# A change to a kernel

A Trainium2 kernel in Tile. Each change is traced through the code before it is run; then its result is given, and at the end why.

## The inputs

From the reference program:

~~~python
D_MODEL = 1024
BATCH = 1
SEQ = 256
DEPTH = 2
N_A_LAYERS = DEPTH // 2
N_B_LAYERS = DEPTH - N_A_LAYERS
N_DENSE = (DEPTH + 1) // 2
N_MOE = DEPTH // 2
RWKV_HEAD = 64
RWKV_HEADS = D_MODEL // RWKV_HEAD
DECAY_LORA = 64
AAA_LORA = 64
GATE_LORA = 160
LNX_EPS = 64e-5
ATTN_HEAD = 64
GROUP_HEADS = 8
DILATED_GROUPS = ((128, 1), (512, 4), (2048, 16))
N_GROUPS = len(DILATED_GROUPS)
Q_WIDTH = N_GROUPS * GROUP_HEADS * ATTN_HEAD
ATTN_OUT = GROUP_HEADS * ATTN_HEAD
Q_BLOCK = 128
ROPE_THETA = 10000.0
D_FF = 2816
N_EXPERTS = 8
TOP_K = 2
D_FF_EXPERT = 3584
MOE_BLOCK = 256
DEEPNORM_ALPHA = (2 * DEPTH) ** 0.25
DEEPNORM_BETA = (8 * DEPTH) ** -0.25
LN_EPS = 1e-5
SUB_MOD = DEPTH * 2 * 3 * D_MODEL
ADA_WIDTH = SUB_MOD + 2 * D_MODEL
kernel_name = 'yoco_rwkv7_dilated_attn_moe'
~~~

The reference program's inputs, by name, type and shape:

~~~text
x: float32 [1, 256, 1024]
c: float32 [1, 1024]
ada_w: float32 [1024, 14336]
ada_b: float32 [14336]
ln_g: float32 [2, 2, 1024]
ln_b: float32 [2, 2, 1024]
rw_mu: float32 [1, 6, 1024]
rw_w_rkv: float32 [1, 1024, 3072]
rw_w0: float32 [1, 1024]
rw_w1: float32 [1, 1024, 64]
rw_w2: float32 [1, 64, 1024]
rw_a0: float32 [1, 1024]
rw_a1: float32 [1, 1024, 64]
rw_a2: float32 [1, 64, 1024]
rw_g1: float32 [1, 1024, 160]
rw_g2: float32 [1, 160, 1024]
rw_k_k: float32 [1, 1024]
rw_k_a: float32 [1, 1024]
rw_r_k: float32 [1, 16, 64]
rw_lnx_g: float32 [1, 1024]
rw_lnx_b: float32 [1, 1024]
rw_w_out: float32 [1, 1024, 1024]
kv_w: float32 [1024, 3072]
attn_w_q: float32 [1, 1024, 1536]
attn_w_o: float32 [1, 512, 1024]
ffn_w_gu: float32 [1, 1024, 5632]
ffn_w_down: float32 [1, 2816, 1024]
moe_router: float32 [1, 1024, 8]
moe_w_gu: float32 [1, 8, 1024, 7168]
moe_w_down: float32 [1, 8, 3584, 1024]
~~~

## The kernel

This version passes the check below. Parts that the changes do not touch are left out, as marked.

~~~python
import math
from contextlib import ExitStack
import numpy as np
import concourse.bass as bass
import concourse.tile as tile
from concourse import mybir
from concourse._compat import with_exitstack
import concourse._compat as _compat
def _warn_once_fixed(msg, *args, **kwargs):
    pass
_compat.warn_once_per_call_stack = _warn_once_fixed
try:
# ... lines 13 to 20 left out
OP = mybir.AluOpType
AX = mybir.AxisListType
D = 1024
S = 256
# ... lines 25 to 35 left out
def _consts():
# ... lines 37 to 58 left out
    for b in range(2):
        qq = b * 128 + p
        nk = 128 * (b + 1)
        kk = np.arange(nk)[None, :]
# ... lines 63 to 72 left out
    for tt in range(2):
        sl = slice(tt * 128, tt * 128 + 128)
# ... lines 75 to 78 left out
def tile_kernel(ctx: ExitStack, tc: tile.TileContext, cst_d, att_d, x, c, ada_w, ada_b, ln_g, ln_b, mu, w_rkv,
# ... lines 80 to 82 left out
    SY = nc.sync
# ... lines 84 to 87 left out
    def ringed(key, bufs, t_):
        r = rings.setdefault(key, [])
        r.append(t_.tensor.name)
        if len(r) > bufs:
            free[t_.tensor.name] = used.get(r.pop(0), 0.0)
        return t_
    def load(t_, src):
        n = 1
        for d_ in t_.shape:
            n *= d_
        k = t_.tensor.name
        clk["DMA"] = max(clk["DMA"], free.get(k, 0.0)) + n * 4 / 360
        rdy[k] = clk["DMA"] + 2000
        SY.dma_start(t_, src)
    HAMT, LAT = 3250, 150
    ham = {"tick": 0, "n": 0, "warm": False, "col": -1}
    class Engine:
        def __init__(self, real, nm):
            self.real, self.nm = real, nm
        def cost(self, op, o, w, start):
# ... lines 108 to 125 left out
            if self.nm == "SC":
                return 55 + n * 0.82 + (0 if op == "copy" else 80)
            return {"V": 70 + n / 0.96, "GP": 60 + n * 2.2 + (70 if n < 512 else 0)}[self.nm]
        def start(self, aps, o=None):
            return max([clk[self.nm]] + [rdy.get(r.tensor.name, 0.0) for r in aps])
        def __getattr__(self, op):
            fn = getattr(self.real, op)
            def call(*a, **kw):
                o = a[0]
                start = max(clk[self.nm], free.get(o.tensor.name, 0.0))
                aps = [r for r in list(a[1:]) + list(kw.values()) if isinstance(r, bass.AP)]
# ... lines 137 to 146 left out
    V, SC, GP, PE = Engine(nc.vector, "V"), Engine(nc.scalar, "SC"), Engine(nc.gpsimd, "GP"), Engine(nc.tensor, "PE")
    PSUM = bass.MemoryType.PSUM
    def dbg(name, ap):
        if name in _DBG:
            SY.dma_start(_DBG[name], ap)
    cp = ctx.enter_context(tc.tile_pool(name="cp", bufs=1))
    mm_pool = ctx.enter_context(tc.tile_pool(name="mm", bufs=4, space=PSUM))
    ps_stack = ExitStack()
    ps_pool = [ps_stack.enter_context(tc.tile_pool(name="ps", bufs=1, space=PSUM))]
    ps_lane, one_bank = [0], [False]
    whl = ctx.enter_context(tc.tile_pool(name="whl", bufs=2))
    adap = ctx.enter_context(tc.tile_pool(name="adap", bufs=1))
    def mmt():
        return ringed("mm", 4, mm_pool.tile([128, 512], F32, name="mmb"))
    def pst(shape=(128, 512), dt=F32):
        if one_bank[0]:
            return ringed("mm", 4, mm_pool.tile(list(shape), dt, name="mmb"))
        if len(ps_pool) == 1:
            ps_lane[0] = (ps_lane[0] + 1) % 4
            return ps_pool[0].tile(list(shape), dt, name="psb", tag=f"psb{ps_lane[0]}")
        return ringed("ps", 4, ps_pool[1].tile(list(shape), dt, name="psb"))
    rw_stack = ExitStack()
    rawr = rw_stack.enter_context(tc.tile_pool(name="rawr", bufs=4))
    raw_pools = [rawr] * 4
    whl_pools = [whl] * 2
    seq = {"raw": 0, "whl": 0}
    def rawt(kk, n):
        seq["raw"] += 1
        return ringed("raw", len(raw_pools),
                      raw_pools[seq["raw"] % len(raw_pools)].tile([128, kk, n], F32, name="raw", tag="raw"))
    def dbg_x(name, t):
        if name in _DBG:
            SY.dma_start(_DBG[name][0, t * 128:(t + 1) * 128], xres[:, t])
# ... lines 180 to 184 left out
    lmT = {b: cst[:, 448 + 64 * i:512 + 64 * i] for i, b in enumerate((2, 4, 8, 16))}
# ... lines 186 to 191 left out
    SY.dma_start(pp_rows[0:8], c.rearrange("b (r p) -> (b r) p", p=128))
    SY.dma_start(pp_rows[8:56], mu.rearrange("l i (r p) -> (l i r) p", p=128))
    SY.dma_start(pp_rows[56:88], ln_g.rearrange("l j (r p) -> (l j r) p", p=128))
    SY.dma_start(pp_rows[88:120], ln_b.rearrange("l j (r p) -> (l j r) p", p=128))
    SY.dma_start(cst, cst_d)
    ones = cp.tile([128, 128], F32, name="ones")
    GP.memset(ones, 1.0)
    identr = cp.tile([128, 128], F32R, name="identr")
    V.tensor_copy(identr, ident)
    ps = pst((128, 120))
# ... lines 202 to 206 left out
    muT = pp[:, 8:56].rearrange("p (i r) -> p i r", r=8)
    lngT = pp[:, 56:88].rearrange("p (l r) -> p l r", r=8)
    lnbT = pp[:, 88:120].rearrange("p (l r) -> p l r", r=8)
    mods = {}
    def ada_end(idx, acc):
        ps = pst((128, 256))
# ... lines 213 to 217 left out
        SC.copy(row, ps)
        yield PE, row
        ps = pst((128, 2, 128))
# ... lines 221 to 223 left out
        o = cp.tile([128, 8], F32, name=f"mod{idx}")
        V.tensor_scalar(o.rearrange("p (g j) -> p g j", j=2), ps.rearrange("p j (g x) -> p g j x", x=32)[:, :, :, 0],
                        0.0 if idx in (0, 3, 6, 9, 12) else 1.0, None, op0=OP.add)
        mods[idx] = o
    def ada_begin(idx, acc=None):
        if acc is None:
            acc = adap.tile([128, D], F32, name="acc", bufs=1)
        GP.memset(acc, 0.0)
        SY.dma_start(acc[0:1], ada_b[idx * D:(idx + 1) * D].rearrange("(o n) -> o n", o=1))
        return acc
    def ada_task(idx, acc=None):
        acc = ada_begin(idx, acc)
        q = 0
        while q < 8:
            n = 1 if len(ps_pool) == 1 else 2
            rw = rawt(n, D)
            load(rw, ada_w[q * 128:(q + n) * 128, idx * D:(idx + 1) * D].rearrange("(k p) n -> p k n", p=128))
            for kk in range(n):
                col = cs_act[:, q:q + 1]
                if q in bg_pool:
                    SC.activation(rw[:, kk], rw[:, kk], AF.Copy, scale=col)
                    GP.tensor_tensor(acc, acc, rw[:, kk], op=OP.add)
                else:
                    V.scalar_tensor_tensor(acc, rw[:, kk], col, acc, op0=OP.mult, op1=OP.add)
                q += 1
                yield
        for _ in ada_end(idx, acc):
            pass
        yield
    def ada_lane(idx):
# ... lines 254 to 260 stand in the diff
                    yield SC, rw
                    SC.activation(rw[:, 0, csl], rw[:, 0, csl], AF.Copy, scale=cs_act[:, q:q + 1])
                for hf in range(2):
# ... lines 264 to 269 stand in the diff
    bg_pool = set()
    def bg_add(*idx):
        bg.extend(ada_task(i) for i in idx)
    def bg_step(n=1):
        while n > 0 and bg:
            try:
                next(bg[0])
                n -= 1
            except StopIteration:
                bg.pop(0)
    def bg_until(idx):
        while idx not in mods:
            bg_step()
    def bcast_mod(idx, pool):
        bg_until(idx)
        o = pool.tile([128, D], F32, name="gate1", bufs=1)
        for hf in range(2):
            ps = pst()
            for i in range(4):
                k = hf * 4 + i
                PE.matmul(ps[:, i * 128:(i + 1) * 128], mods[idx][:, k:k + 1].to_broadcast([128, 128]), ident,
                          start=True, stop=True)
            SC.copy(o[:, hf * 512:(hf + 1) * 512], ps)
# ... lines 293 to 297 left out
        V.tensor_scalar(i, v.bitcast(I32), 1, None, op0=OP.logical_shift_right)
# ... lines 299 to 305 left out
    def rsqrt_g(pool, v, shape, nm, out):
# ... lines 307 to 309 left out
        V.tensor_scalar(i, v.bitcast(I32), 1, None, op0=OP.logical_shift_right)
# ... lines 311 to 317 left out
        out.append(y)
    def round_robin(makers, lanes, others=(), until=None):
        todo, act, others = list(makers), {}, list(others)
        while todo or act or others:
            for lane in range(lanes):
                if lane not in act and todo:
                    act[lane] = todo.pop(0)(lane)
            for lane in list(act):
                if next(act[lane], "end") == "end":
                    del act[lane]
            for g in list(others):
                if next(g, "end") == "end":
                    others.remove(g)
    cnt = [0]
    def split(raw, kk, n, every=0):
        seq["whl"] += 1
        pool = whl_pools[seq["whl"] % len(whl_pools)]
        hi = ringed("whi", len(whl_pools), pool.tile([128, kk, n], F32R, name="whi", tag="whi"))
        lo = ringed("wlo", len(whl_pools), pool.tile([128, kk, n], F32R, name="wlo", tag="wlo"))
        SC.copy(hi, raw)
        cnt[0] += 1
        e = GP if every and cnt[0] % every == 0 else V
        e.tensor_tensor(lo, raw, hi.bitcast(F32), op=OP.subtract)
        return hi, lo
    def mm3(ps, lh, ll, rh, rl, start, stop):
        PE.matmul(ps, lh, rh, start=start, stop=False)
        PE.matmul(ps, lh, rl, start=False, stop=False)
        PE.matmul(ps, ll, rh, start=False, stop=stop)
    def bcast_row(t, src):
        SY.dma_start(t, bass.AP(tensor=src.tensor, offset=src.offset, ap=[[0, 128], [1, t.shape[1]]]))
    def hl_sink(hi, lo):
        def sink(t, hf, tmp):
            sl = slice(t * 128, (t + 1) * 128)
            SC.copy(hi[:, hf * 4:hf * 4 + 4, sl], tmp)
            V.tensor_tensor(lo[:, hf * 4:hf * 4 + 4, sl], tmp, hi[:, hf * 4:hf * 4 + 4, sl].bitcast(F32),
                            op=OP.subtract)
        return sink
    def wstream(w, K, n0, n):
        step = 4 if n <= 512 else 2
        for kq in range(K // (128 * step)):
            rw = rawt(step, n)
            load(rw, w[kq * 128 * step:(kq + 1) * 128 * step, n0:n0 + n].rearrange("(k p) n -> p k n", p=128))
            sub = 1 if n > 512 else 2
            for s0 in range(0, step, sub):
                hi, lo = split(rw[:, s0:s0 + sub], sub, n)
                if s0 == 0 and (n <= 512 or kq % 2 == 0):
                    bg_step(2)
                for s in range(sub):
                    yield kq * step + s0 + s, hi[:, s], lo[:, s]
    def proj2(xh, xl, w, K, n0, n, first=False, mid=()):
        pss = [mmt() for _ in range(2)]
        nk = K // 128
        def mm(t, k, hi, lo):
            sl = slice(t * 128, (t + 1) * 128)
            mm3(pss[t][:, :n], xh[:, k, sl], xl[:, k, sl], hi, lo, k == 0, k == nk - 1)
        kept = []
        for k, hi, lo in wstream(w, K, n0, n):
            mm(0, k, hi, lo)
            if first:
                kept.append((k, hi, lo))
            else:
                mm(1, k, hi, lo)
            if k == 3:
                while mid:
                    mid.pop(0)()
        for x_ in kept:
            mm(1, *x_)
        return pss
    def proj_wide(xh, xl, w, K, last=4, stream=None, mid=()):
        pss = [[mmt() for _ in range(2)] for _ in range(2)]
        nk = K // 128
        def mm(t, k, hi, lo):
            sl = slice(t * 128, (t + 1) * 128)
            for hf in range(2):
                csl = slice(hf * 512, (hf + 1) * 512)
                mm3(pss[t][hf], xh[:, k, sl], xl[:, k, sl], hi[:, csl], lo[:, csl], k == 0, k == nk - 1)
        kept = []
        for k, hi, lo in stream or wstream(w, K, 0, D):
            if k == 2:
                while mid:
                    mid.pop(0)()
            mm(0, k, hi, lo)
            if k >= nk - last:
                kept.append((k, hi, lo))
            else:
                mm(1, k, hi, lo)
        for x_ in kept:
            mm(1, *x_)
        return pss
    up = rw_stack.enter_context(tc.tile_pool(name="up", bufs=2))
    a_stack = ExitStack()
    ap_ = a_stack.enter_context(tc.tile_pool(name="ap", bufs=1))
    hT = ap_.tile([128, 8, S], F32, name="hT")
    xxT = ap_.tile([128, 8, S], F32, name="xxT")
    bg.extend((ada_task(0), ada_task(1, xxT.rearrange("p k s -> p (k s)")[:, 0:D])))
    bg_step(12)
    xload = [up.tile([128, D], F32, name=f"xload{t}", tag=f"ksb{t}", bufs=1) for t in range(2)]
    for t in range(2):
        load(xload[t], x[0, t * 128:(t + 1) * 128])
    for t in range(2):
        for hf in range(2):
            ps = pst((128, 4, 128))
            for i in range(4):
                k = hf * 4 + i
                PE.transpose(ps[:, i], xload[t][:, k * 128:(k + 1) * 128], ident)
            SC.copy(hT[:, hf * 4:hf * 4 + 4, t * 128:(t + 1) * 128], ps)
    bg_until(1)
    sh0, sc0 = mods[0], mods[1]
    def modulate(k):
        V.tensor_scalar(hT[:, k], hT[:, k], sc0[:, k:k + 1], sh0[:, k:k + 1], op0=OP.mult, op1=OP.add)
# ... lines 428 to 519 stand in the diff
    yg = []
    def row_tiles(c_):
        csl = slice(c_ * 256, (c_ + 1) * 256)
        o = []
        for nm, src, n in (("kk", k_k[0], 1), ("ka", k_a[0], 1), ("rk", r_k.rearrange("l h n -> l (h n)")[0], 1),
                           ("lg", lnx_g[0], 2), ("lb", lnx_b[0], 2)):
            o.append(up.tile([128, 256], F32, name=f"row_{nm}", bufs=n))
            bcast_row(o[-1], src[csl])
        return o
    def h4(ap):
        return ap.rearrange("p (h n) -> p h n", n=64)
    def halves(fn):
        fn(slice(0, 64), 0)
        fn(slice(64, 128), 1)
    def bc4(ap, sl=slice(0, 128)):
        return ap[sl].unsqueeze(1).to_broadcast([sl.stop - sl.start, 4, 64])
    def rep(ap):
# ... lines 537 to 542 stand in the diff
        k_ = ksb[t][:, csl]
        if t == 0:
            rows[c_] = row_tiles(c_)
        bkk, bka, brk, blg, blb = rows[c_]
        def lt(nm, tag, shape=(128, 256)):
            return ringed((lane, tag), 1, up.tile(list(shape), F32, name=f"{nm}_{i}", tag=f"L{lane}{tag}", bufs=1))
        def lps(shape):
            return ringed(("ps", lane), 1, ps_pool[0].tile(list(shape), F32, name="psb", tag=f"psb{lane}"))
        def l4(nm, tag):
            return lt(nm, tag, (128, 4, 64))
        def mm64(ps, lh, rh):
            for h in range(4):
                for ch in range(2):
                    sl = slice(ch * 64, ch * 64 + 64)
                    PE.matmul(ps[sl, h], lh(sl, ch, h), rh(sl, ch, h), start=True, stop=True)
        def newton(v, nm):
            i_ = lt(nm + "i", "n0", (128, 4)).bitcast(I32)
            y = lt(nm + "y", "n1", (128, 4))
            a = lt(nm + "a", "n2", (128, 4))
            yield V, v
            V.tensor_scalar(i_, v.bitcast(I32), 1, None, op0=OP.logical_shift_right)
            yield V, i_
# ... lines 565 to 575 left out
        yield PE, lw, la, w2t
        z = lps((128, 2, 256))
        PE.matmul(z[:, 0], lw[0:65, tsl], w2t[0:65, csl], start=True, stop=True)
        PE.matmul(z[:, 1], la[:, tsl], a2t[:, csl], start=True, stop=True)
        kQ = lt("kQ", "t34", (128, 2, 256))
        kkr = kQ[:, 0]
        yield GP, k_
        GP.tensor_tensor(kkr, k_, bkk, op=OP.mult)
        yield SC, z
        sg = lt("sg", "t0")
        SC.activation(sg, z[:, 0], AF.Tanh, scale=0.5)
        ta = lt("ta", "t1")
        SC.activation(ta, z[:, 1], AF.Tanh, scale=0.5)
        yield PE, sg
        cs = lps((128, 256))
        PE.matmul(cs, triI, sg, start=True, stop=True)
# ... lines 592 to 596 left out
        SC.activation(P, cs, AF.Exp, scale=-0.5 * KAPPA, bias=biasP)
        yield V, cs
        V.tensor_tensor(sg, cs, sg, op=OP.subtract)
        yield SC, cs
        Q = kQ[:, 1]
        SC.activation(Q, cs, AF.Exp, scale=0.5 * KAPPA, bias=biasQ)
        yield V, k2
        V.scalar_tensor_tensor(k2, k2, 2.0, k_, op0=OP.add, op1=OP.mult)
        yield SC, sg
        SC.activation(sg, sg, AF.Exp, scale=-0.5 * KAPPA, bias=biasE)
# ... lines 607 to 616 left out
        V.reduce_sum(ss, h4(sq), axis=AX.X)
        yield SC, pcp
        PC = lt("PC", "s1", (128, 2, 2))
        SC.copy(PC, pcp)
        yield V, ss
        V.tensor_scalar(ss, ss, 1e-24, None, op0=OP.max)
        rn = yield from newton(ss, "rn")
        yield V, rn
        V.tensor_tensor(h4(kkr), h4(kkr), rep(rn), op=OP.mult)
# ... lines 626 to 629 left out
        V.tensor_tensor(kkr, kkr, Q, op=OP.mult)
        yield lambda: (c_, t) in rsb
        r_ = rsb[c_, t]
        R = P
        yield V, r_, P
        V.tensor_tensor(R, r_, P, op=OP.mult)
        yield GP, r_
        rk = lt("rk", "t5")
        GP.tensor_tensor(rk, r_, brk, op=OP.mult)
        done[0, c_] = done.get((0, c_), 0) + 1
        yield PE, A, R
        ART = lt("ART", "ART", (128, 2, 2, 2, 64))
        ps = lps((128, 2, 2, 2, 64))
        for src, a in ((A, 0), (R, 1)):
            for p in range(2):
                PE.transpose(ps[:, a, p].rearrange("q c t -> q (c t)"), src[:, p * 128:(p + 1) * 128], ident)
        yield V, kkr
        BKn = lt("BKn", "BKn", (128, 2, 256))
        halves(lambda sl, ch: V.scalar_tensor_tensor(BKn[sl, ch], ta[sl], 1.0, kkr[sl], op0=OP.add, op1=OP.mult))
# ... lines 649 to 652 left out
        for a in range(2):
            SC.copy(ART[:, :, :, a, :], ps[:, a])
        yield PE, BKn
        BKT = lt("BKT", "BS", (128, 2, 2, 128))
        ps = lps((128, 2, 2, 128))
# ... lines 658 to 661 left out
        SC.copy(BKT, ps)
        SM = lt("SM", "SM", (128, 2, 4, 128))
        for par in range(2):
            sl = slice(par * 64, par * 64 + 64)
            yield PE, BKT, ART
            ps = lps((128, 2, 2, 128))
            for ch in range(2):
                for pr in range(2):
                    PE.matmul(ps[:, ch, pr], BKT[sl, pr, ch, :], ART[sl, pr, ch].rearrange("q a t -> q (a t)"),
                              start=True, stop=True)
            for ch in range(2):
                yield V, ps
                V.tensor_tensor(SM[:, ch, par::2, :], ps[:, ch], smask.unsqueeze(1).to_broadcast([128, 2, 128]),
                                op=OP.mult)
        yield GP, k2, rk
        GP.tensor_tensor(rk, rk, k2, op=OP.mult)
# ... lines 678 to 689 left out
        V.tensor_tensor(E, SMA, bc4(lmT1), op=OP.mult)
        yield V, E
        V.tensor_tensor(E, E, bc4(i64), op=OP.add)
        yield V, E
        T = tr32(E)
        for b in (2, 4, 8, 16):
            Nb = l4("Nb", "t1")
            yield GP, SMA
            GP.tensor_tensor(Nb, SMA, bc4(lmT[b]), op=OP.mult)
            yield PE, Nb, T
            ps = lps((128, 4, 64))
            mm64(ps, lambda sl, ch, h: Nb[sl, h], lambda sl, ch, h: T[sl, h])
            yield SC, ps
            halves(lambda sl, ch: SC.copy(X[sl, :, ch * 64:ch * 64 + 64], ps[sl]))
# ... lines 704 to 713 left out
        ps = lps((128, 4, 32))
        for ch in range(2):
            s0, s1 = slice(ch * 64, ch * 64 + 32), slice(ch * 64 + 32, ch * 64 + 64)
            for h in range(4):
                PE.matmul(ps[s1, h], SM[s0, ch, h, 32:64], T[s0, h, 0:32], start=True, stop=True,
                          tile_position=(ch * 64, ch * 64 + 32))
        yield SC, ps
        for ch in range(2):
            s1 = slice(ch * 64 + 32, ch * 64 + 64)
            SC.copy(X[s1, :, 0:32], ps[s1])
        yield PE, X
        ps = lps((128, 4, 32))
# ... lines 726 to 736 left out
        V.reduce_sum(bon, h4(rk), axis=AX.X)
        V.tensor_scalar(bon, bon, 0.5, None, op0=OP.mult)
        yield lambda: (c_, t) in vsb
        v_ = vsb[c_, t]
        yield SC, v_
        SV = lt("SV", "BS", (128, 2, 256))
        SC.copy(SV[64:128, 0], v_[0:64])
        SC.copy(SV[0:64, 1], v_[64:128])
        yield GP,
        GP.memset(SV[0:64, 0], 0.0)
        GP.memset(SV[64:128, 1], 0.0)
        U = l4("U", "t0")
        Y = l4("Y", "t5")
        for ch in range(2):
            sl = slice(ch * 64, ch * 64 + 64)
            yield lambda: ST_n.get(c_, 0) >= t * 2 + ch
            st = ST.get(c_)
            for par in range(2):
# ... lines 755 to 757 left out
                for pr in range(2):
                    h = pr * 2 + par
                    PE.matmul(ps[sl, pr], SM[:, ch, h, 0:64], SV[:, ch, h * 64:(h + 1) * 64], start=True,
                              stop=st is None)
                    if st is not None:
                        PE.matmul(ps[sl, pr], ART[hs, pr, ch, 0], st[hs, pr], start=False, stop=True)
                yield SC, ps
                SC.copy(U[sl, par::2], ps[sl])
            yield PE, U
            ps = lps((128, 4, 64))
            for h in range(4):
                PE.matmul(ps[sl, h], E[sl, h], U[sl, h], start=True, stop=True)
            yield SC, ps
            SC.copy(h4(SV[sl, ch]), ps[sl])
            if not (t == 1 and ch == 1):
# ... lines 773 to 779 left out
                sn = up.tile([128, 2, 64], F32, name=f"ST{c_ % 2}_{ch}", bufs=1)
                pcb = PC[:, :, ch:ch + 1].to_broadcast([128, 2, 64])
                if st is None:
# ... lines 783 to 787 left out
                ST[c_] = sn
                ST_n[c_] = t * 2 + ch + 1
            for par in range(2):
# ... lines 791 to 793 left out
                for pr in range(2):
                    h = pr * 2 + par
                    PE.matmul(ps[sl, pr], SM[:, ch, h, 64:128], SV[:, ch, h * 64:(h + 1) * 64], start=True,
                              stop=st is None)
                    if st is not None:
                        PE.matmul(ps[sl, pr], ART[hs, pr, ch, 1], st[hs, pr], start=False, stop=True)
                yield SC, ps
                SC.copy(Y[sl, par::2], ps[sl])
        yield GP, v_, bon
        GP.tensor_tensor(h4(v_), h4(v_), rep(bon), op=OP.mult)
        yield GP, v_
        GP.tensor_tensor(v_, v_, blb, op=OP.add)
        yield V, Y
        sm = lt("ysum", "s0", (128, 4))
        V.reduce_sum(sm, Y, axis=AX.X)
        yield V, sm
        V.tensor_scalar(sm, sm, -1.0 / 64.0, None, op0=OP.mult)
        yield V, sm
        V.tensor_tensor(Y, Y, rep(sm), op=OP.add)
        yield SC, Y
        yf = Y.rearrange("p h n -> p (h n)")
        sq = lt("ysq", "t1")
        SC.activation(sq, yf, AF.Square)
        yield V, sq
        ss = lt("yss", "s0", (128, 4))
        V.reduce_sum(ss, h4(sq), axis=AX.X)
        yield V, ss
        V.tensor_scalar(ss, ss, 1.0 / 64.0, LNX_EPS, op0=OP.mult, op1=OP.add)
        rn = yield from newton(ss, "yn")
        yield V, rn
        V.tensor_tensor(Y, Y, rep(rn), op=OP.mult)
        yield GP, Y
        GP.tensor_tensor(yf, yf, blg, op=OP.mult)
        yield V, yf, v_
        V.tensor_tensor(yf, yf, v_, op=OP.add)
# ... lines 829 to 835 stand in the diff
        yield lambda: yg
        yield PE, yf
        ps = lps((128, 2, 128))
        for p in range(2):
            PE.transpose(ps[:, p], yf[:, p * 128:(p + 1) * 128], ident)
        yield SC, ps
        SC.copy(yg[0][:, ksl, tsl], ps)
        yield V, ps, yg[0]
# ... lines 844 to 878 stand in the diff
                    yield SC, ps[t]
# ... lines 880 to 885 stand in the diff
        yg.append(ap_.tile([128, 8, S], F32R, name="ygl", tag="xxT"))
# ... lines 887 to 898 stand in the diff
                tsl = slice(t * 128, (t + 1) * 128)
# ... lines 900 to 920 stand in the diff
                if need[0] is PE:
                    tick, f = divmod(at, 3413)
                    warm = ham["warm"] if tick == ham["tick"] else tick == ham["tick"] + 1 and ham["n"] >= HAMT
                    behind = f / 3413 * PACE - (ham["n"] if tick == ham["tick"] else 0)
                    if not warm:
                        at -= (order >= 100) * COLDB
                    elif behind > 0:
                        at -= (order >= 100) * BEHB
                    else:
                        at += (order >= 100) * AHEADB
                if order == 103:
                    at += ADAB
                if best is None or (at, order) < best[0]:
                    best = ((at, order), k_)
            for k_ in [k_ for k_, v in tasks.items() if v[2] is None]:
                del tasks[k_]
                best = None if best and best[1] == k_ else best
# ... lines 938 to 954 stand in the diff
    a_stack.close()
    rw_stack.close()
    ps_stack.close()
    ps_pool.append(ctx.enter_context(tc.tile_pool(name="ps2", bufs=4, space=PSUM)))
    pn = ctx.enter_context(tc.tile_pool(name="pn", bufs=1))
    raw2 = ctx.enter_context(tc.tile_pool(name="raw2", bufs=5))
    raw_pools[:] = [raw2] * 5
    rings.pop("raw")
    whl2 = ctx.enter_context(tc.tile_pool(name="whl2", bufs=2))
    whl_pools.extend([whl2] * 2)
    xres = pn.tile([128, 2, D], F32, name="xres")
    SY.dma_start(xres, x[0].rearrange("(t p) d -> p t d", p=128))
    def ln_rows(l, j):
        gb = pn.tile([128, D], F32, name="lngb")
        bcast_row(gb, ln_g[l, j])
        bb = pn.tile([128, D], F32, name="lnbb")
        bcast_row(bb, ln_b[l, j])
        return gb, bb
    def mod_ab(ln, sc, sh, nm):
        A = pn.tile([128, 8], F32, name=nm + "A")
        V.tensor_tensor(A, lngT[:, ln], sc, op=OP.mult)
        B = pn.tile([128, 8], F32, name=nm + "B")
        V.tensor_tensor(B, lnbT[:, ln], sc, op=OP.mult)
        V.tensor_tensor(B, B, sh, op=OP.add)
        return A, B
    def post_norm_t(t, yps, gate1, gb, bb, mods, final=None):
        u = pn.tile([128, D], F32, name="u", bufs=2)
        st = pn.tile([128, 2, 6], F32, name="bnst", bufs=2)
        for hf in range(2):
            csl = slice(hf * 512, (hf + 1) * 512)
            V.tensor_tensor(u[:, csl], yps[hf], gate1[:, csl], op=OP.mult)
            V.scalar_tensor_tensor(u[:, csl], xres[:, t, csl], ALPHA, u[:, csl], op0=OP.mult, op1=OP.add)
            V.bn_stats(st[:, hf], u[:, csl])
# ... lines 988 to 992 left out
        rs = rsqrt(pn, ve, [128, 1], "ln")
        nm = pn.tile([128, 1], F32, name="bnnm", bufs=2)
        V.scalar_tensor_tensor(nm, mv[:, 0:1], -1.0, rs, op0=OP.mult, op1=OP.mult)
        SC.activation(u, u, AF.Identity, scale=rs, bias=nm)
        yield
        if mods:
            for hf in range(2):
                ps = pst((128, 4, 128))
# ... lines 1001 to 1003 left out
                for A, B, sink in mods:
# ... lines 1005 to 1011 left out
        eng = V if final else GP
        eng.tensor_tensor(u, u, gb, op=OP.mult)
        eng.tensor_tensor(xres[:, t], u, bb, op=OP.add)
        if final:
            final(t)
    def post_norm(yps, *a, **kw):
        for t in range(2):
            for _ in post_norm_t(t, yps[t], *a, **kw):
                pass
    bg_pool.intersection_update((1, 3, 5, 7))
    fstk = ExitStack()
    fp = fstk.enter_context(tc.tile_pool(name="fp", bufs=1))
# ... lines 1024 to 1026 left out
    A, B = mod_ab(0, mods[4], mods[3], "m01")
    xh = fp.tile([128, 8, S], F32R, name="f_xh")
    xl = fp.tile([128, 8, S], F32R, name="f_xl")
    post_norm(ops_, gate00, gb, bb, [(A, B, hl_sink(xh, xl))])
    for t in range(2):
        dbg_x('x1', t)
    fh = fp.tile([128, DFF // 128, S], F32R, name="f_h")
    fl = fp.tile([128, DFF // 128, S], F32R, name="f_l")
    later = []
    def f_tr(t, j, nb, s_):
        ps = pst((128, 4, 128))
        for i in range(nb):
            PE.transpose(ps[:, i], s_[:, i * 128:(i + 1) * 128], ident)
        sl = slice(t * 128, (t + 1) * 128)
        SC.copy(fh[:, j * 4:j * 4 + nb, sl], ps[:, :nb])
        V.tensor_tensor(fl[:, j * 4:j * 4 + nb, sl], ps[:, :nb], fh[:, j * 4:j * 4 + nb, sl].bitcast(F32),
                        op=OP.subtract)
    for j in range(6):
        n = min(512, DFF - j * 512)
        gps = proj2(xh, xl, f_gu[0], D, j * 512, n, first=j == 0, mid=later)
        sg = []
        for t in range(2):
            s_ = fp.tile([128, 512], F32, name="f_s", bufs=4)
            SC.activation(s_[:, :n], gps[t][:, :n], AF.Silu)
            sg.append(s_)
        ups = proj2(xh, xl, f_gu[0], D, DFF + j * 512, n)
        for t in range(2):
            V.tensor_tensor(sg[t][:, :n], sg[t][:, :n], ups[t][:, :n], op=OP.mult)
            later.append(lambda t=t, j=j, nb=n // 128, s_=sg[t]: f_tr(t, j, nb, s_))
# ... lines 1056 to 1061 left out
    SY.dma_start(att, att_d)
# ... lines 1063 to 1068 left out
    Akv, Bkv = mod_ab(1, mods[13], mods[12], "mkv")
    Aq, Bq = mod_ab(1, mods[7], mods[6], "m10")
    kvh = kq.tile([128, 8, S], F32R, name="kvh")
    kvl = kq.tile([128, 8, S], F32R, name="kvl")
    qh = tpl.tile([128, 8, S], F32R, name="qh")
    ql = tpl.tile([128, 8, S], F32R, name="ql")
# ... lines 1075 to 1078 left out
    def rope_T(pss, nm):
        o = tpl.tile([128, 4, S], F32, name=nm)
        def tr(t, raf):
            ps = pst((128, 4, 128))
            for p in range(4):
                PE.transpose(ps[:, p], raf[:, p * 128:(p + 1) * 128], ident)
            SC.copy(o[:, :, t * 128:(t + 1) * 128], ps)
        for t in range(2):
            ra = tpl.tile([128, 8, 64], F32, name="ra", tag="sc_s", bufs=2)
            rb = tpl.tile([128, 8, 64], F32, name="rb")
            p8 = pss[t].rearrange("p (h n) -> p h n", n=64)
            V.tensor_tensor(ra, p8, cosb[t].unsqueeze(1).to_broadcast([128, 8, 64]), op=OP.mult)
            V.tensor_tensor(rb[:, :, 0:32], p8[:, :, 32:64],
                            sinb[t][:, 0:32].unsqueeze(1).to_broadcast([128, 8, 32]), op=OP.mult)
            V.tensor_tensor(rb[:, :, 32:64], p8[:, :, 0:32],
                            sinb[t][:, 32:64].unsqueeze(1).to_broadcast([128, 8, 32]), op=OP.mult)
# ... lines 1095 to 1145 left out
    def attn_out(b):
# ... lines 1147 to 1150 left out
        of = o_.rearrange("p h n -> p (h n)")
        ps = pst((128, 4, 128))
        for p in range(4):
            PE.transpose(ps[:, p], of[:, p * 128:(p + 1) * 128], ident)
        sl = slice(b * 128, (b + 1) * 128)
        SC.copy(oT_h[:, :, sl], ps)
        V.tensor_tensor(oT_l[:, :, sl], ps, oT_h[:, :, sl].bitcast(F32), op=OP.subtract)
    for g in range(3):
        pss = proj2(kvh, kvl, kv_w, D, 1536 + g * 512, 512, mid=later)
# ... lines 1160 to 1175 left out
    def moe_sink(t, hf, tmp):
# ... lines 1177 to 1181 left out
        ps = pst((128, 4, 128))
        for i in range(4):
            PE.transpose(ps[:, i], tmp[:, i], ident)
        csl = slice(hf * 512, (hf + 1) * 512)
# ... lines 1186 to 1189 left out
    def tok_tile(t):
        attn_out(t)
        yield
        pss = [mmt() for _ in range(2)]
# ... lines 1194 to 1196 left out
        for k, hi, lo in wo_w:
            sl = slice(t * 128, (t + 1) * 128)
            for hf in range(2):
                csl = slice(hf * 512, (hf + 1) * 512)
# ... lines 1201 to 1213 left out
        for _ in range(2):
# ... lines 1215 to 1218 left out
    for _ in tok_tile(1):
        pass
    L = pn.tile([128, 2, 8], F32, name="L")
    V.tensor_copy(L, lps[0][:, 0:16].rearrange("p (t e) -> p t e", e=8))
    astk.close()
    ep = ctx.enter_context(tc.tile_pool(name="ep", bufs=1))
# ... lines 1225 to 1233 left out
        V.reduce_max(m, Lx, axis=AX.X)
        cnd = et_(nm + "c")
        V.tensor_tensor(cnd, Lx, b8(m), op=OP.is_equal)
        V.scalar_tensor_tensor(cnd, cnd, -100.0, iota8, op0=OP.mult, op1=OP.add)
        ix = et_(nm + "i", (128, 2))
        V.tensor_reduce(ix, cnd, axis=AX.X, op=OP.min)
        V.tensor_scalar(ix, ix, 100.0, None, op0=OP.add)
        oh = et_(nm + "o")
        V.tensor_tensor(oh, iota8, b8(ix), op=OP.is_equal)
# ... lines 1243 to 1248 left out
    V.tensor_tensor(e2, mx2, mx1, op=OP.subtract)
    SC.activation(e2, e2, AF.Exp)
    wt1 = et_("wt1", (128, 2))
    V.tensor_scalar(wt1, e2, 1.0, None, op0=OP.add)
    V.reciprocal(wt1, wt1)
    V.tensor_tensor(e2, e2, wt1, op=OP.mult)
    M = et_("M")
    V.tensor_tensor(M, oh1, oh2, op=OP.add)
    Wt = et_("Wt")
    V.tensor_tensor(Wt, oh1, b8(wt1), op=OP.mult)
    V.tensor_tensor(oh2, oh2, b8(e2), op=OP.mult)
    V.tensor_tensor(Wt, Wt, oh2, op=OP.add)
# ... lines 1261 to 1272 left out
    V.tensor_scalar(rank, rank, 1000.0, None, op0=OP.add)
    macc = ep.tile([128, 2, D], F32, name="macc")
    class Expert:
        def __init__(self, gu, dn, rcol, wcol, first):
            self.gu, self.dn, self.rcol, self.wcol, self.first = gu, dn, rcol, wcol, first
        def disp(self):
# ... lines 1279 to 1286 left out
            self.xh = ep.tile([128, 8, 128], F32R, name="xeh", bufs=2)
            self.xl = ep.tile([128, 8, 128], F32R, name="xel", bufs=2)
# ... lines 1289 to 1305 left out
        def up(self, j):
# ... lines 1307 to 1317 left out
        def down(self, j):
            if j == 0:
                self.y = [pst(), pst()]
            for k, hi, lo in wstream(self.dn[j * 512:(j + 1) * 512], 512, 0, D):
                for hf in range(2):
                    csl = slice(hf * 512, (hf + 1) * 512)
                    mm3(self.y[hf], self.ah[:, k], self.al[:, k], hi[:, csl], lo[:, csl], j == 0 and k == 0,
                        j == 6 and k == 3)
        def fin(self):
            yh = ep.tile([128, D], F32R, name="yh")
            yl = ep.tile([128, D], F32R, name="yl")
            for hf in range(2):
                csl = slice(hf * 512, (hf + 1) * 512)
                SC.copy(yh[:, csl], self.y[hf])
                V.tensor_tensor(yl[:, csl], self.y[hf], yh[:, csl].bitcast(F32), op=OP.subtract)
            for t in range(2):
                for hf in range(2):
                    csl = slice(hf * 512, (hf + 1) * 512)
# ... lines 1336 to 1392 left out
def kernel(**inputs):
# ... lines 1394 to 1398 left out
    for name, a in [('cst', cst), ('att', att)] + [(n, inputs[n]) for n in _INS]:
        a = np.ascontiguousarray(a)
        arrays[f"in_{name}_dram"] = a
        args.append(nc.dram_tensor(f"in_{name}_dram", a.shape, mybir.dt.from_np(a.dtype), kind="ExternalInput").ap())
    for i, (shape, dtype) in enumerate(_OUTS):
        args.append(nc.dram_tensor(f"out_{i}_dram", shape, mybir.dt.from_np(np.dtype(dtype)),
                                   kind="ExternalOutput").ap())
# ... lines 1406 to 1409 left out
~~~

## The check

Each version is built for the chip and then run in the instruction-level simulator with its race detector on. The run must end, and the outputs must be finite and agree with the reference within bounds. A version can fail by a data race, a semaphore race, a deadlock, NaN or inf, wrong values, a read of memory that it has not written, or a refusal by the build. The simulator fills memory that was never written with NaN and refuses most reads of bytes that still belong to an earlier tile. Tile gives a tile its slot at its first write; tiles of one tag take their slots in the order in which the code first writes them, while other ready work may be reordered; a deadlock over slots is found when the kernel is built. The race detector takes semaphore waits and drains, with what follows from them, as order. Queue order serves between TensorE's matmuls and transposes, except in the row-tile case below; on another engine it does not order a compute instruction's write after an earlier compute instruction's read, whatever the distance. It also counts as data races, when nothing orders them, two engines on one PSUM bank and 32-partition quadrant, reads included; two matmuls from different row tiles of one tiling mode into one bank and quadrant; and two Pool instructions in which different Q7 cores both read or both write the same 16 partitions, the cores being counted from each operand's start partition. A wait on an engine's compute instruction covers its earlier compute instructions. Most reads of SBUF or PSUM bytes last written under another tensor's name are refused, padding included.

## Change 1, to the kernel above

~~~diff
--- before.py
+++ after.py
@@ -254,7 +254,8 @@
         for i in idx:
             acc = ada_begin(i)
             for q in range(8):
-                rw = rawt(1, D)
+                yield lambda: raw_free() and ksb
+                idx, rw = raw_get(1, D)
                 load(rw[:, 0], ada_w[q * 128:(q + 1) * 128, i * D:(i + 1) * D])
                 for hf in range(2):
                     csl = slice(hf * 512, (hf + 1) * 512)
@@ -264,6 +265,8 @@
                     csl = slice(hf * 512, (hf + 1) * 512)
                     yield GP, rw, acc
                     GP.tensor_tensor(acc[:, csl], acc[:, csl], rw[:, 0, csl], op=OP.add)
+                rw_done.add(idx)
+            yield lambda: not mm_open[0]
             yield PE, acc
             yield from ada_end(i, acc)
     bg = []
@@ -428,92 +431,154 @@
         V.tensor_tensor(xxT[:, k, 1:S], hT[:, k, 0:S - 1], hT[:, k, 1:S], op=OP.subtract)
         V.tensor_scalar(xxT[:, k, 0:1], hT[:, k, 0:1], -1.0, None, op0=OP.mult)
     xv = {i: [ap_.tile([128, 8, S], F32R, name=f"x{i}{w}") for w in "hl"] for i in (0, 2)}
-    vtmp = up.tile([128, 4, S], F32, name="vtmp", tag="g2t", bufs=1)
-    def rv_variant(i, k):
-        v = vtmp[:, (2 * k + i // 2) % 4]
-        xh, xl = xv[i]
-        GP.tensor_tensor(v, xxT[:, k], muT[:, i, k:k + 1].to_broadcast([128, S]), op=OP.mult)
-        GP.tensor_tensor(v, v, hT[:, k], op=OP.add)
-        SC.copy(xh[:, k], v)
-        GP.tensor_tensor(xl[:, k], v, xh[:, k].bitcast(F32), op=OP.subtract)
-    def variant(i, k, eng):
-        v = ap_.tile([128, S], F32, name="var", bufs=3)
-        eng.scalar_tensor_tensor(v, xxT[:, k], muT[:, i, k:k + 1], hT[:, k], op0=OP.mult, op1=OP.add)
-        return v
-    KEV = 0
-    def proj_g(i, pss):
-        pss.extend([mmt() for _ in range(2)] for _ in range(2))
-        def prep(k):
-            rw = rawt(1, D)
-            load(rw[:, 0], w_rkv[0, k * 128:k * 128 + 128, i * D:(i + 1) * D])
+    vtmp = up.tile([128, 2, 2, S], F32, name="vtmp", tag="g2t", bufs=1)
+    vtmp = [vtmp[:, 0], vtmp[:, 1]]
+    modn, kmm, mm_open = [0], [0], [True]
+    rwn, rw_done, fed, nfed, nused = [0], set(), {}, [0], [0]
+    loads, kx, xvn = {}, {}, {0: 0, 2: 0}
+    parts = [("k", k, 0, 0) for k in range(8)] + [("rv", c_, i, q) for c_ in range(4) for i in (0, 2) for q in range(2)] \
+        + [("o", k, 0, 0) for k in range(8)]
+    def raw_free():
+        return rwn[0] < 4 or rwn[0] - 4 in rw_done
+    def raw_get(kk, n):
+        rwn[0] += 1
+        return rwn[0] - 1, rawt(kk, n)
+    def loader():
+        for j, (kind, c_, i, q) in enumerate(parts):
+            yield lambda: raw_free() and j < nfed[0] + AHEAD and (j < 26 or 2 in mods)
+            if kind == "rv":
+                idx, rw = raw_get(4, 256)
+                load(rw, w_rkv[0, q * 512:(q + 1) * 512, i * D + c_ * 256:i * D + c_ * 256 + 256].rearrange(
+                    "(k p) n -> p k n", p=128))
+            else:
+                idx, rw = raw_get(1, D)
+                rs = slice(c_ * 128, c_ * 128 + 128)
+                load(rw[:, 0], w_rkv[0, rs, D:2 * D] if kind == "k" else w_out[0, rs])
+            loads[j] = idx, rw
+            if j == 2:
+                load(lw1, w1[0].rearrange("(k p) n -> p k n", p=128))
+                load(la1, a1[0].rearrange("(k p) n -> p k n", p=128))
+                for h in range(2):
+                    load(lg1[h], g1[0, h * 512:(h + 1) * 512].rearrange("(k p) n -> p k n", p=128))
+            if j == 7:
+                SY.dma_start(w2t[96:128], g2[0, 128:160])
+                SY.dma_start(w2t[0:64], w2[0])
+                SY.dma_start(w2t[64:65], w0)
+                SY.dma_start(a2t[0:64], a2[0])
+                SY.dma_start(a2t[64:65], a0)
+    def splitter():
+        for j, (kind, c_, i, q) in enumerate(parts):
+            yield lambda: j in loads and nused[0] >= j - 1
+            idx, rw = loads.pop(j)
+            yield SC, rw
+            seq["whl"] += 1
+            pool = whl_pools[seq["whl"] % len(whl_pools)]
+            sh = [128, 4, 256] if kind == "rv" else [128, 1, D]
+            hi = ringed("whi", len(whl_pools), pool.tile(sh, F32R, name="whi", tag="whi"))
+            lo = ringed("wlo", len(whl_pools), pool.tile(sh, F32R, name="wlo", tag="wlo"))
+            SC.copy(hi, rw)
+            yield V, rw, hi
+            V.tensor_tensor(lo, rw, hi.bitcast(F32), op=OP.subtract)
+            rw_done.add(idx)
+            fed[j] = hi, lo
+            nfed[0] = j + 1
+    def mod_task():
+        for k in range(8):
+            yield lambda: k < len(kx) + 2
+            yield V, hT
             modulate(k)
-            v = variant(i, k, V)
-            xh = ap_.tile([128, S], F32R, name="xh", bufs=2)
-            xl = ap_.tile([128, S], F32R, name="xl", bufs=2)
+            modn[0] = k + 1
+    def variant(i, k, v):
+        V.scalar_tensor_tensor(v, xxT[:, k], muT[:, i, k:k + 1], hT[:, k], op0=OP.mult, op1=OP.add)
+    def kvar_task():
+        for k in range(8):
+            yield lambda: modn[0] > k and kmm[0] >= k - 1
+            yield V, xxT
+            v = vbuf[:, 3]
+            variant(1, k, v)
+            yield SC, v
+            xh = ringed("xh", 2, ap_.tile([128, S], F32R, name="xh", bufs=2))
+            xl = ringed("xl", 2, ap_.tile([128, S], F32R, name="xl", bufs=2))
             SC.copy(xh, v)
+            yield V, v, xh
             V.tensor_tensor(xl, v, xh.bitcast(F32), op=OP.subtract)
-            return xh, xl, *split(rw, 1, D, KEV)
-        nxt_ = prep(0)
+            kx[k] = xh, xl
+    ksb = []
+    def k_task():
+        kps = [[mmt() for _ in range(2)] for _ in range(2)]
         for k in range(8):
-            xh, xl, hi, lo = nxt_
-            rv_variant(0, k)
-            rv_variant(2, k)
-            if k < 7:
-                nxt_ = prep(k + 1)
+            yield lambda: k in kx and k in fed
+            xh, xl = kx[k]
+            hi, lo = fed[k]
             for t in range(2):
-                yield
                 tsl = slice(t * 128, (t + 1) * 128)
                 for cg in range(2):
+                    yield PE, xl, lo
                     csl = slice(cg * 512, (cg + 1) * 512)
-                    mm3(pss[t][cg], xh[:, tsl], xl[:, tsl], hi[:, 0, csl], lo[:, 0, csl], k == 0, k == 7)
-    kps = []
-    for _ in proj_g(1, kps):
-        pass
-    ksb = []
-    for t in range(2):
-        ksb.append(up.tile([128, D], F32, name=f"ksb{t}", tag=f"ksb{t}", bufs=1))
-        for cg in range(2):
-            (SC.copy if cg else V.tensor_copy)(ksb[t][:, cg * 512:(cg + 1) * 512], kps[t][cg])
-    lw1 = rawt(8, 64)
-    SY.dma_start(lw1, w1[0].rearrange("(k p) n -> p k n", p=128))
-    la1 = rawt(8, 64)
-    SY.dma_start(la1, a1[0].rearrange("(k p) n -> p k n", p=128))
-    lg1 = [rawt(4, 160) for _ in range(2)]
-    for q in range(2):
-        SY.dma_start(lg1[q], g1[0, q * 512:(q + 1) * 512].rearrange("(k p) n -> p k n", p=128))
-    g2t = up.tile([128, D], F32, name="g2t", tag="g2t", bufs=1)
-    SY.dma_start(g2t, g2[0, 0:128])
+                    mm3(kps[t][cg], xh[:, tsl], xl[:, tsl], hi[:, 0, csl], lo[:, 0, csl], k == 0, k == 7)
+            kmm[0] = nused[0] = k + 1
+        for t in range(2):
+            o = up.tile([128, D], F32, name=f"ksb{t}", tag=f"ksb{t}", bufs=1)
+            for cg in range(2):
+                yield (SC if cg else V), kps[t][cg]
+                (SC.copy if cg else V.tensor_copy)(o[:, cg * 512:(cg + 1) * 512], kps[t][cg])
+            ksb.append(o)
+        mm_open[0] = False
+    def rvvar_task(i):
+        xh, xl = xv[i]
+        for k in range(8):
+            yield lambda: modn[0] > k
+            yield GP, xxT
+            v = vtmp[i // 2][:, k % 2]
+            GP.tensor_tensor(v, xxT[:, k], muT[:, i, k:k + 1].to_broadcast([128, S]), op=OP.mult)
+            GP.tensor_tensor(v, v, hT[:, k], op=OP.add)
+            yield SC, vtmp[i // 2]
+            SC.copy(xh[:, k], v)
+            yield GP, xh
+            GP.tensor_tensor(xl[:, k], v, xh[:, k].bitcast(F32), op=OP.subtract)
+            xvn[i] = k + 1
+    lw1 = up.tile([128, 8, 64], F32, name="lw1", tag="L0BKn", bufs=1)
+    la1 = up.tile([128, 8, 64], F32, name="la1", tag="L1BKn", bufs=1)
+    lg1 = [up.tile([128, 4, 160], F32, name="lg1", tag=f"L{j}SM", bufs=1) for j in range(2)]
+    vbuf = up.tile([128, 4, S], F32, name="vbuf", tag="L2SM", bufs=1)
     w2t = up.tile([128, D], F32, name="w2t", bufs=1)
-    SY.dma_start(w2t[96:128], g2[0, 128:160])
-    SY.dma_start(w2t[0:64], w2[0])
-    SY.dma_start(w2t[64:65], w0)
     a2t = up.tile([65, D], F32, name="a2t", bufs=1)
-    SY.dma_start(a2t[0:64], a2[0])
-    SY.dma_start(a2t[64:65], a0)
     lw = up.tile([128, S], F32, name="lw", bufs=1)
     la = up.tile([65, S], F32, name="la", bufs=1)
     lga = up.tile([128, S], F32, name="lga", bufs=1)
     lgb = lw[96:128]
     GP.memset(lw[64:65], 1.0)
     GP.memset(la[64:65], 1.0)
-    psw = pst((64, S))
-    psa = pst((128, S))[64:128]
-    for k in range(8):
-        v = variant(3, k, V)
-        PE.matmul(psw, lw1[:, k], v, start=k == 0, stop=k == 7)
-        v = variant(4, k, V)
-        PE.matmul(psa, la1[:, k], v, start=k == 0, stop=k == 7)
-    SC.activation(lw[0:64], psw, AF.Tanh)
-    SC.copy(la[0:64], psa)
-    psg = pst((128, S))
-    psg2 = pst((32, S))
-    for k in range(8):
-        v = variant(5, k, V)
-        PE.matmul(psg, lg1[k // 4][:, k % 4, 0:128], v, start=k == 0, stop=k == 7)
-        PE.matmul(psg2, lg1[k // 4][:, k % 4, 128:160], v, start=k == 0, stop=k == 7)
-    for dst, src in ((lga, psg), (lgb, psg2)):
-        SC.activation(dst, src, AF.Tanh, scale=0.5)
-        V.tensor_scalar(dst, dst, 0.5, 0.5, op0=OP.mult, op1=OP.add)
+    g2t = []
+    def lora_task():
+        psw, psa, psg, psg2 = (ringed(("ps", j), 1, ps_pool[0].tile([128, S], F32, name="psb", tag=f"psb{j}"))
+                               for j in range(4))
+        psw, psa, psg2 = psw[0:64], psa[64:128], psg2[0:32]
+        for k in range(8):
+            yield lambda: modn[0] > k
+            vs = []
+            for i in (3, 4, 5):
+                yield V, xxT
+                vs.append(vbuf[:, i - 3])
+                variant(i, k, vs[-1])
+            yield PE, vs[0], vs[1], lw1, la1
+            PE.matmul(psw, lw1[:, k], vs[0], start=k == 0, stop=k == 7)
+            PE.matmul(psa, la1[:, k], vs[1], start=k == 0, stop=k == 7)
+            for ps, sl in ((psg, slice(0, 128)), (psg2, slice(128, 160))):
+                yield PE, vs[2], lg1[k // 4]
+                PE.matmul(ps, lg1[k // 4][:, k % 4, sl], vs[2], start=k == 0, stop=k == 7)
+        yield SC, psw
+        SC.activation(lw[0:64], psw, AF.Tanh)
+        yield SC, psa
+        SC.copy(la[0:64], psa)
+        for dst, src in ((lga, psg), (lgb, psg2)):
+            yield SC, src
+            SC.activation(dst, src, AF.Tanh, scale=0.5)
+            yield V, dst
+            V.tensor_scalar(dst, dst, 0.5, 0.5, op0=OP.mult, op1=OP.add)
+        yield lambda: xvn[0] == xvn[2] == 8
+        g2t.append(up.tile([128, D], F32, name="g2t", tag="g2t", bufs=1))
+        SY.dma_start(g2t[0], g2[0, 0:128])
     LANES = 4
     ST, ST_n = {}, {}
     rows, rsb, vsb, done = {}, {}, {}, {}
@@ -537,6 +602,7 @@
         return ap.unsqueeze(2).to_broadcast([128, 4, 64])
     def unit(i, lane):
         c_, t = divmod(i, 2)
+        yield lambda: len(ksb) == 2 and g2t
         tsl = slice(t * 128, (t + 1) * 128)
         csl = slice(c_ * 256, (c_ + 1) * 256)
         ksl = slice(c_ * 2, c_ * 2 + 2)
@@ -829,7 +895,7 @@
         done[2, c_] = done.get((2, c_), 0) + 1
         yield PE, lga
         gps = lps((128, 256))
-        PE.matmul(gps, lga[:, tsl], g2t[:, csl], start=True, stop=False)
+        PE.matmul(gps, lga[:, tsl], g2t[0][:, csl], start=True, stop=False)
         PE.matmul(gps, lgb[:, tsl], w2t[96:128, csl], start=False, stop=True, tile_position=(96, 0))
         yield V, yf, gps
         V.tensor_tensor(yf, yf, gps, op=OP.mult)
@@ -844,35 +910,24 @@
         V.tensor_tensor(yg[1][:, ksl, tsl], ps, yg[0][:, ksl, tsl].bitcast(F32), op=OP.subtract)
         done["y", c_] = done.get(("y", c_), 0) + 1
     def rv_task():
-        parts = [(c_, i, q) for c_ in range(4) for i in (0, 2) for q in range(2)]
-        ready = {}
-        def prep(c_, i, q):
-            rw = rawt(4, 256)
-            load(rw, w_rkv[0, q * 512:(q + 1) * 512, i * D + c_ * 256:i * D + c_ * 256 + 256].rearrange(
-                "(k p) n -> p k n", p=128))
-            yield SC, rw
-            seq["whl"] += 1
-            pool = whl_pools[seq["whl"] % len(whl_pools)]
-            hi = ringed("whi", len(whl_pools), pool.tile([128, 4, 256], F32R, name="whi", tag="whi"))
-            lo = ringed("wlo", len(whl_pools), pool.tile([128, 4, 256], F32R, name="wlo", tag="wlo"))
-            SC.copy(hi, rw)
-            yield V, rw, hi
-            V.tensor_tensor(lo, rw, hi.bitcast(F32), op=OP.subtract)
-            ready[c_, i, q] = hi, lo
-        yield from prep(*parts[0])
-        for n, (c_, i, q) in enumerate(parts):
-            if n + 1 < len(parts):
-                yield from prep(*parts[n + 1])
+        yield lambda: len(ksb) == 2
+        for j, (kind, c_, i, q) in enumerate(parts):
+            if kind != "rv":
+                continue
             xh, xl = xv[i]
-            hi, lo = ready.pop((c_, i, q))
+            yield lambda: j in fed
+            hi, lo = fed[j]
             if q == 0:
+                mm_open[0] = True
                 ps = [mmt()[:, 0:256] for _ in range(2)]
             for k in range(4):
+                kk = q * 4 + k
                 for t in range(2):
+                    yield lambda: xvn[i] > kk
                     yield PE, hi, lo, xl, ps[t]
                     tsl = slice(t * 128, (t + 1) * 128)
-                    kk = q * 4 + k
                     mm3(ps[t], xh[:, kk, tsl], xl[:, kk, tsl], hi[:, k], lo[:, k], kk == 0, kk == 7)
+            nused[0] = j + 1
             if q == 1:
                 yield lambda: c_ < 2 or done.get((i, c_ - 2), 0) == 2
                 for t in range(2):
@@ -880,6 +935,7 @@
                     o = up.tile([128, 256], F32, name=f"{'r' if i == 0 else 'v'}sb{t}", bufs=2)
                     SC.copy(o, ps[t])
                     (rsb if i == 0 else vsb)[c_, t] = o
+                mm_open[0] = False
     def yg_task():
         yield lambda: len(vsb) >= 2
         yg.append(ap_.tile([128, 8, S], F32R, name="ygh", tag="hT"))
@@ -887,12 +943,11 @@
     ops_ = []
     def wo_task():
         yield lambda: len(vsb) == 8 and 2 in mods
+        mm_open[0] = True
         ops_.extend([mmt() for _ in range(2)] for _ in range(2))
         for k in range(8):
-            rw = rawt(1, D)
-            load(rw[:, 0], w_out[0, k * 128:(k + 1) * 128])
-            yield SC, rw
-            hi, lo = split(rw, 1, D)
+            yield lambda: 24 + k in fed
+            hi, lo = fed[24 + k]
             for t in range(2):
                 yield lambda: done.get(("y", k // 2), 0) > t
                 yield PE, hi, lo, yg[0], yg[1]
@@ -900,21 +955,23 @@
                 for hf in range(2):
                     csl = slice(hf * 512, (hf + 1) * 512)
                     mm3(ops_[t][hf], yg[0][:, k, tsl], yg[1][:, k, tsl], hi[:, 0, csl], lo[:, 0, csl], k == 0, k == 7)
+            nused[0] = 25 + k
     def spin(n_units, others):
         tasks = {}
         nxt = 0
-        for j, g in enumerate(others):
-            tasks[f"o{j}"] = [100 + j, g, next(g, None)]
+        for order, g in others:
+            tasks[f"o{order}"] = [order, g, next(g, None)]
         while True:
             for lane in range(LANES):
                 if lane not in tasks and nxt < n_units:
                     g = unit(nxt, lane)
                     tasks[lane] = [nxt, g, next(g)]
                     nxt += 1
-            best = None
+            best, moved = None, False
             for k_, (order, g, need) in tasks.items():
                 while callable(need) and need():
                     need = tasks[k_][2] = next(g, None)
+                    moved = True
                 if need is None or callable(need):
                     continue
                 at = need[0].start(need[1:])
@@ -938,17 +995,20 @@
             if not tasks:
                 return
             if best is None:
-                assert nxt < n_units or any(v[2] is None for v in tasks.values()), "stuck"
+                assert moved or nxt < n_units, "stuck"
                 continue
             v = tasks[best[1]]
             v[2] = next(v[1], None)
+    AHEAD = 2
     PACE, COLDB, BEHB, AHEADB, ADAB = 3300, 0, 0, 0, 0
     bg_pool.update(range(8))
     one_bank[0] = True
     with tc.manual_schedule(engines={mybir.EngineType.PE, mybir.EngineType.DVE, mybir.EngineType.Activation,
                                      mybir.EngineType.Pool}):
         if _DBG.get("pr"): print("spin start", clk)
-        spin(8, [rv_task(), yg_task(), wo_task(), ada_lane((3, 4, 2))])
+        spin(8, [(-5, mod_task()), (-4, kvar_task()), (-3, k_task()), (50, splitter()), (51, loader()), (60, lora_task()),
+                 (70, rvvar_task(0)), (71, rvvar_task(2)), (100, rv_task()), (101, yg_task()), (102, wo_task()),
+                 (103, ada_lane((3, 4, 2)))])
         if _DBG.get("pr"): print("spin end", clk)
     bg_add(12, 13, 5, 6, 7, 8, 9, 10, 11)
     one_bank[0] = False
~~~

### Trace

1. The hunks in order.
 - `ada_lane`: raw tiles now come through `raw_get`, gated by `raw_free() and ksb`; `rw_done.add(idx)` follows each q, and `not mm_open[0]` precedes `ada_end`.
 - The large hunk: straight-line K projection and LoRA become tasks. `vtmp` is [128,2,2,256] in tag g2t; `lw1`/`la1` go to L0BKn/L1BKn, `lg1` to L0SM/L1SM, `vbuf` to L2SM; the LoRA PSUM goes to psb0..3.
 - `unit`: waits for `len(ksb) == 2 and g2t`; `g2t[0]` replaces `g2t`.
 - `rv_task` and `wo_task`: consume `fed[j]`, advance `nused`, toggle `mm_open`.
 - `spin`: takes (order, generator) pairs; the stuck test uses `moved`. `AHEAD = 2`.

2. Ada hunk. `idx, rw = raw_get(1, D)` overwrites `idx` inside `for i in idx`. Does the loop break? The for statement holds an iterator over the original tuple (3,4,2), so it does not. `raw_free`, `ksb` and `mm_open` are closure names bound before `spin` starts any generator.

3. Raw ring, 4 slots. The test is `rwn[0] < 4 or rwn[0] - 4 in rw_done`. The first four allocations replace ada_task tiles whose reads are already emitted. Allocation 4 needs 0 in `rw_done`, added by the splitter after both SC and V reads, or by ada after its GP adds. `spin` calls `next`, in which `raw_get` runs, right after the test passes, so no other task slips between them. Every release is therefore emitted before the load that needs it.

4. hi/lo ring, 2 slots. Part j is split once `nused[0] >= j - 1`. For j=2, nused≥1 means part 0's matmuls are emitted; for j=8, `nused[0]` reaches 7 after k=6; for j=24, 23 comes after part 22; for j=31, `25 + k` = 30 comes after k=5, part 29. Each time part j-2 is fully read in emission order. Sizes agree: 4*256 = 1*1024.

5. Can the raw ring and consumers wait in a circle? The loader holds at most parts nfed and nfed+1. The oldest needs nused≥nfed-1, which the consumers reach with parts already fed. An ada tile progresses through SC and GP without waiting on mm. Parts 24 and 25 load before ada ends, but split once nused is 23 and 24, which rv reaches without waiting for ada. Part 26 waits for `2 in mods`, so ada keeps raw slots. No cycle.

6. mm pool, 4 banks. `k_task` holds four with `mm_open` True. Afterwards rv holds two; its copies are emitted before the next `mmt()`. `ada_end` copies its first ps before asking for the second, so one more is live: three of four. Could `wo_task` take all four while ada needs one? It waits for `2 in mods`, and 2 is last in (3,4,2), stored after the V read of its ps. Could ada starve because rv reopens at once? The last rv part leaves `mm_open` False, and wo cannot set it before ada finishes. This closes.

7. xh/xl, bufs 2: `kmm[0] >= k - 1` means k-2 is consumed when k is written. `mod_task` runs at most two ahead through `k < len(kx) + 2`; kvar needs only modn and kmm; `k_task` needs kx and fed. k=0: modn 1, kx has 0, fed has 0, matmuls, kmm 1. k=7: kmm≥6. No stall.

8. Tiles borrowed from lane tags. BKn is 2*256=512 words, `lw1` 8*64=512. SM is 1024, `vbuf` 1024, `lg1` 640. No tag grows, and the three `var` buffers are gone. Units touch these only after `g2t` is appended, after all LoRA reads, and after two ksb, hence after all kvar reads of `vbuf[:, 3]`. g2t shares vtmp's tag and is written after `xvn[0] == xvn[2] == 8`, with the xl reads emitted. ygh/ygl replace hT/xxT; their first writes are in units, behind the same gate.

9. LoRA PSUM. psw, psa, psg and psg2 each have a whole bank, so a `start` clears nothing of another group; the Trainium skill's PSUM page gives the zero region as the 2 KiB bank times the written quadrants. SC reads psw after the last PE write, and Tile places the wait. The later `lps` tiles reuse psb0..3 after the reads. Unwritten partitions are not read: 0:64, 64:128 and 0:32 are exactly the written ones.

10. Does a LoRA matmul precede the load of `lw1`? `yield PE, vs[0], vs[1], lw1, la1` is not a condition; an unloaded tile has `rdy` 0. The load sits at `j == 2`, which needs `2 < nfed[0] + 2`, so the splitter's V step for part 0 must be emitted first. Take T as the DMA clock after ada 1's last tile. Part 0 adds 1456 and 2000, ready at about T+3456. V cannot begin modulate before `mods[1]`: T+2000, a 1137 ns multiply-add, then two PE steps, an SC copy and a V op, near T+4000 or later. Call that T0. V takes mod 0 and mod 1 (order -5) before kvar's variant (-4, about 337). The splitter's SC copy costs 895 and starts by T0, so hi is ready near T0+900. When V reaches order 50 against 60, the splitter goes first and nfed becomes 1. LoRA needs three V variants before its PE step, so the load is emitted first. `lg1` is loaded in the same step. The cost lines are partly left out, so this closes by margin, not by a condition.

11. w2t/a2t load at `j == 7`. Units need ksb, which needs part 7 fed, hence loaded; the code after that load runs in the same step. The rows read, 0:65 and 96:128, are written.

12. rvvar: halves `vtmp[i // 2]` are separate per task, with `k % 2` inside. Writes after the SC and GP reads of k-2 are Tile dependencies in emission order. All Pool operands here start at partition 0 except the lw/la memsets, which are unchanged. rv reads `xh[:, kk]` behind `xvn[i] > kk`, set after xl is emitted. For r and v, q=1, k=3: kk=7 needs xvn 8.

13. `unit` first yields a lambda, so `ksb[t]` is read after two entries exist. `yg` gets both tiles in one step. In `spin`, any lambda that passes sets `moved`; if a pass changes state after an earlier task was tested, `moved` keeps the loop alive. Keys `o-5`..`o103` are distinct. Every lambda is read while its generator is suspended, so j and k are current.

14. Values: k uses `w_rkv[..., D:2 * D]` with variant 1; r and v keep their slices; LoRA keeps 3, 4, 5 and the same activations; parts 24+k carry w_out rows k*128. The arithmetic is unchanged.

15. Every slot reuse follows emission of its reads, and no unsatisfied gate was found. The riskiest new access is the LoRA read of `lw1`; it is ordered by `(at, order)` with the splitter at 50 and LoRA at 60, with a margin of about 900 ns for the hi copy plus LoRA's three V steps. The forecast is a pass, with read-before-write as the residual risk.

Verdict before the run: it passes the check (chance of passing: 80 in 100).

### Result

The version passed the check.

## Why change 1 passed

A near version deadlocked:

~~~text
DeadlockException: Deadlock detected!
Tile vbuf_212 (needed by I-284, InstTensorScalarPtr from kernel.py::145) is waiting for a slot of tag 'L2SM' of pool 'up' (bufs=1); all of that tag's slots are held by vbuf_215.
Tile raw_377 (needed by I-378, InstDMACopy from kernel.py::101) is waiting for a slot of tag 'raw' (without tag= or offset=, a tile's tag is its name) of pool 'rawr' (bufs=4); all of that tag's slots are held by raw_250, raw_263, raw_319, raw_348.
Tile g2t_674 (needed by I-675, InstDMACopy from kernel.py::581) is waiting for a slot of tag 'g2t' (without tag= or offset=, a tile's tag is its name) of pool 'up' (bufs=1); all of that tag's slots are held by vtmp_207.
[cut]
~~~

From that version to this one:

~~~diff
--- before.py
+++ after.py
@@ -495,5 +495,5 @@
             yield lambda: modn[0] > k and kmm[0] >= k - 1
             yield V, xxT
-            v = vbuf[3]
+            v = vbuf[:, 3]
             variant(1, k, v)
             yield SC, v
@@ -541,5 +541,5 @@
     la1 = up.tile([128, 8, 64], F32, name="la1", tag="L1BKn", bufs=1)
     lg1 = [up.tile([128, 4, 160], F32, name="lg1", tag=f"L{j}SM", bufs=1) for j in range(2)]
-    vbuf = [up.tile([128, 4, S], F32, name="vbuf", tag="L2SM", bufs=1)[:, j] for j in range(4)]
+    vbuf = up.tile([128, 4, S], F32, name="vbuf", tag="L2SM", bufs=1)
     w2t = up.tile([128, D], F32, name="w2t", bufs=1)
     a2t = up.tile([65, D], F32, name="a2t", bufs=1)
@@ -560,5 +560,5 @@
             for i in (3, 4, 5):
                 yield V, xxT
-                vs.append(vbuf[i - 3])
+                vs.append(vbuf[:, i - 3])
                 variant(i, k, vs[-1])
             yield PE, vs[0], vs[1], lw1, la1
~~~

The change has two tasks share one `L2SM` slot while their V instructions interleave: `kvar_task` uses `vbuf[:, 3]` for k = 0 to 7, and `lora_task` uses `vbuf[:, i - 3]` for the same range. It holds because `vbuf = up.tile([128, 4, S], F32, name="vbuf", tag="L2SM", bufs=1)` makes one tile with four sections. Both tasks write that one tile, so neither task's write waits for the other to release the slot.

The near version put `up.tile(...)[:, j]` inside a comprehension, making four tiles for one slot. The message says `vbuf_212` waits for a slot of `L2SM`, held by `vbuf_215`. Going by creation order these are likely sections 0 and 3. `kvar_task` writes section 3 first, and its tile is released only after the last access, at k = 7. LoRA's write of section 0 comes earlier in V's scheduled order (V is among the engines of `tc.manual_schedule`), so the later kvar instructions wait behind it. The `raw_377` and `g2t_674` waits are likely consequences: the splitter's subtract and the remaining readers of `vtmp_207` never get through.

The deciding rule is the message's: with `bufs=1`, a tile waits until the tag's slot is free.

On a chip. No chip run of this version is shown, and a pass in the simulator leaves that open.

The trace in hindsight. The forecast was right. Step 8 came closest to the deciding place: it counted `vbuf` at 1024 words and closed the handover of `L2SM` to the units, but never asked how many tiles share that tag during the kvar and LoRA phase; step 15 named `lw1` as the riskiest access instead. Recounts agree: 1456, 1137, 337 and 895 ns, 32 parts, 12 task keys. Step 10 rested on partly left-out cost lines and a guessed T0; the pass settles for this build that `lw1` is loaded before it is read. Step 6 relied on `ada_end`, partly left out; the pass settles that its banks suffice.

To carry over. When straight-line code becomes interleaved tasks sharing a scratch tag with `bufs=1`, count the `tile()` calls behind that tag: sections used at the same time must be slices of one tile, or get tags or slots of their own, not be separate tiles on that one slot.
